# A change to a kernel

A Trainium2 kernel in Tile for eight cores. Each change is traced through the code before it is run; then its result is given, and at the end why.

## The inputs

From the reference program:

~~~python
D_MODEL = 1024
BATCH = 1
SEQ = 1024
DEPTH = 1
ATTN_HEADS = 8
HEAD_DIM = 64
KV_GROUPS = 2
HEADS_PER_GROUP = ATTN_HEADS // KV_GROUPS
ATTN_DIM = ATTN_HEADS * HEAD_DIM
KV_DIM = KV_GROUPS * HEAD_DIM
N_NSA_BRANCHES = 3
CMP_BLOCK = 32
CMP_STRIDE = 16
CMP_HIDDEN = 2 * HEAD_DIM
SLC_BLOCK = 64
N_SELECT = 16
WINDOW = 512
Q_BLOCK = 64
FORCE_BONUS = 1000.0
RWKV_HEADS = 8
RWKV_HEAD_DIM = 64
RWKV_DIM = RWKV_HEADS * RWKV_HEAD_DIM
W_LORA = 64
A_LORA = 64
G_LORA = 128
RWKV_MIX_DIM = 3 * RWKV_DIM + W_LORA + A_LORA + G_LORA
N_BRANCHES = 2
D_FF = 4 * D_MODEL
NSA_DIM = ATTN_DIM + 6 * KV_DIM + N_NSA_BRANCHES * ATTN_HEADS
PROJ_DIM = NSA_DIM + RWKV_MIX_DIM + N_BRANCHES * D_MODEL
RMS_EPS = 1e-6
GN_EPS = 64e-5
NEG_INF = -1e30
kernel_name = "nsa_rwkv7_gated_hybrid"
~~~

The reference program's inputs, by name, type and shape, before any split over the cores:

~~~text
x: bfloat16 [1, 1024, 1024]
mix_norm: bfloat16 [1, 1024]
w_in: bfloat16 [1, 1024, 5144]
q_gain: bfloat16 [1, 64]
k_gain: bfloat16 [1, 3, 64]
cmp_pos: bfloat16 [1, 2, 32, 64]
cmp_w1: bfloat16 [1, 2, 2048, 128]
cmp_w2: bfloat16 [1, 2, 128, 64]
w_attn_branch: bfloat16 [1, 512, 1024]
tok_mix: bfloat16 [1, 1792]
w0: bfloat16 [1, 512]
w_lora_up: bfloat16 [1, 64, 512]
a0: bfloat16 [1, 512]
a_lora_up: bfloat16 [1, 64, 512]
g_lora_up: bfloat16 [1, 128, 512]
k_k: bfloat16 [1, 512]
k_a: bfloat16 [1, 512]
r_k: bfloat16 [1, 8, 64]
ln_x_w: bfloat16 [1, 512]
ln_x_b: bfloat16 [1, 512]
w_rwkv_branch: bfloat16 [1, 512, 1024]
w_out: bfloat16 [1, 1024, 1024]
ffn_norm: bfloat16 [1, 1024]
w_ffn_up: bfloat16 [1, 1024, 4096]
w_ffn_down: bfloat16 [1, 4096, 1024]
~~~

## The kernel

This version passes the check below.

~~~python
import contextlib
import math
import ml_dtypes
import numpy as np
import concourse.bass as bass
from concourse import mybir
ALL = ("core_a", "core_b", "hbm")
F32 = mybir.dt.float32
BF16 = mybir.dt.bfloat16
F16 = mybir.dt.float16
ACT = mybir.ActivationFunctionType
ALU = mybir.AluOpType
AX = mybir.AxisListType
GROUP = [list(range(8))]
NEG = -1.0e30
DECAY = math.exp(-0.5)
SMALL_M = -1.0e7
def input_shard_spec():
    return {
        "x": (None, ALL, None),
        "w_lora_up": (None, None, ALL),
        "a_lora_up": (None, None, ALL),
        "g_lora_up": (None, None, ALL),
        "w0": (None, ALL),
        "a0": (None, ALL),
        "k_k": (None, ALL),
        "k_a": (None, ALL),
        "ln_x_w": (None, ALL),
        "ln_x_b": (None, ALL),
        "r_k": (None, ALL, None),
    }
def _constants():
    i = np.arange(128)
    t, s = np.meshgrid(i, i)
    row, col = s, t
    c = {}
    c["ident"] = np.eye(128)
    c["diag_qk"] = np.where(col <= row, 0.0, NEG)
    c["edge_qk"] = np.where(col > row, 0.0, NEG)
    c["diag_kq"] = np.where(row <= col, 0.0, NEG)
    c["edge_kq"] = np.where(row > col, 0.0, NEG)
    a = np.zeros((128, 2, 128))
    a[:, 0] = row < col
    a[:, 1] = row <= col
    c["amask"] = a.reshape(128, 256)
    m0 = (row // 2 == col // 2) & (row > col)
    c["level0"] = m0.T.astype(float)
    lv = np.zeros((128, 6, 64))
    for l in range(1, 7):
        b = 1 << l
        m = (row // (2 * b) == col // (2 * b)) & (row // b > col // b)
        lv[:, l - 1] = m.reshape(128, 64 // b, 2, b)[:, :, 0].reshape(128, 64)
    c["levels"] = lv.reshape(128, 384)
    blk = np.zeros((128, 128))
    blk[:64, :64] = 1
    blk[64:, 64:] = 1
    c["blockones"] = blk
    c["centre"] = np.eye(128) - blk / 64
    n = np.arange(64)
    q = np.arange(1024)
    ok = (16 * n[None, :] + 31 <= q[:, None]) & (n[None, :] < 63)
    m = np.where(ok, 0.0, NEG)
    c["cmp_qk"] = m.reshape(8, 128, 64).transpose(1, 0, 2).reshape(128, 512)
    e2 = np.zeros((128, 64))
    e2[:64] = np.eye(64)
    e2[64:] = np.eye(64)
    c["eye64"] = e2
    names = ["ident", "blockones"] + [k for k in c if k not in ("ident", "blockones")]
    off, o = {}, 0
    for k in names:
        off[k] = (o, c[k].shape[1])
        o += c[k].shape[1]
    return np.concatenate([c[k] for k in names], 1).astype(ml_dtypes.bfloat16), off
def kernel(tc, ins, outs):
    nc = tc.nc
    out = outs[0]
    PE, V, A, G, SY = nc.tensor, nc.vector, nc.scalar, nc.gpsimd, nc.sync
    def mm(o, l, r, start=True, stop=True):
        return PE.matmul(o, lhsT=l, rhs=r, start=start, stop=stop, skip_group_check=True)
    pid = nc.partition_id()
    cdata, coff = _constants()
    ctab = nc.inline_tensor(cdata, name="ctab")
    st = contextlib.ExitStack()
    with st:
        cp = st.enter_context(tc.tile_pool(name="cp", bufs=1))
        bg = st.enter_context(tc.tile_pool(name="bg", bufs=4))
        ps2 = st.enter_context(tc.tile_pool(name="ps2", bufs=2, space=bass.MemoryType.PSUM))
        ps1 = st.enter_context(tc.tile_pool(name="ps1", bufs=3, space=bass.MemoryType.PSUM))
        pso = st.enter_context(tc.tile_pool(name="pso", bufs=1, space=bass.MemoryType.PSUM))
        wks = contextlib.ExitStack()
        wk = wks.enter_context(tc.tile_pool(name="wk", bufs=1))
        def PO(shape, dt=F32):
            return pso.tile(shape, dt, tag="po", name="po")
        NOSYNC = mybir.DependencyInfo(mybir.DependencyClass.NoSync, mybir.DependencyReason.DATA)
        tabs = [[], []]
        def tab(n, inst):
            if n:
                for e in tabs[0]:
                    tc.add_manual_dep(inst.ins, e.ins.name, NOSYNC, reason="table order")
            else:
                tabs[0].append(inst)
            return inst
        def P1(shape, dt=F32):
            return ps1.tile(shape, dt, tag="p1", name="p1")
        def P2(shape, dt=F32):
            return ps2.tile(shape, dt, tag="p2", name="p2")
        def T(name, shape, dt, pool=None):
            return (pool or cp).tile(shape, dt, name=name)
        A.preload_act_table_set("abs_reciprocal_sqrt_and_small")
        w_in = ins["w_in"][0]
        ph1 = contextlib.ExitStack()
        phL = contextlib.ExitStack()
        pL = phL.enter_context(tc.tile_pool(name="phL", bufs=1, side="right"))
        p1p = ph1.enter_context(tc.tile_pool(name="ph1", bufs=1))
        xo = T("xo", [128, 1024], BF16)
        SY.dma_start(out=xo[:], in_=ins["x"][0])
        mnb = T("mnb", [128, 8], BF16)
        A.dma_start(out=mnb[:], in_=ins["mix_norm"][0].rearrange("(k p) -> p k", p=128))
        cst = T("cst", [128, cdata.shape[1]], BF16)
        A.dma_start(out=cst[:, 0:256], in_=ctab[:, 0:256])
        lw = T("lw", [128, 64], BF16)
        A.dma_start(out=lw[0:64, :], in_=ins["w_lora_up"][0])
        A.dma_start(out=lw[64:128, :], in_=ins["a_lora_up"][0])
        lg = T("lg", [128, 64], BF16)
        A.dma_start(out=lg[:], in_=ins["g_lora_up"][0])
        def C(k):
            o, n = coff[k]
            return cst[:, o:o + n]
        mkt = T("mkt", [1, 8], F32)
        marks = []
        SYNC = mybir.DependencyInfo(mybir.DependencyClass.Sync, mybir.DependencyReason.DATA)
        def mark():
            trig = [i for i in nc.cur_bb.bb.instructions if "HostgenTrigger" in type(i).__name__ or "HostgenTrigger" in str(i)][-1]
            with tc.issue_after(trig):
                m = G.memset(mkt[:, len(marks):len(marks) + 1], 0.0)
            marks.append(m)
        def hold(dma):
            tc.add_manual_dep(dma.ins, marks[-1].ins.name, SYNC, reason="after the exchange")
        wv = w_in.rearrange("(kt p) c -> p kt c", p=128)
        wL = p1p.tile([128, 8, 256], BF16, name="wL", tag="wL")
        SY.dma_start(out=wL[:], in_=wv[:, :, 2840:3096])
        wR = p1p.tile([128, 8, 256], BF16, name="wR", tag="wR")
        for j in (1, 0, 2):
            SY.dma_start(out=wR[:, :, 64 * j:64 * j + 64], in_=wv[:, :, bass.ds(pid * 64 + 1304 + 512 * j, 64)])
        SY.dma_start(out=wR[:, :, 192:256], in_=wv[:, :, bass.ds(pid * 64, 64)])
        def col(ap):
            return ap.rearrange("(p o) -> p o", o=1)
        lo64 = slice(0, 64)
        NV = 40
        vb = T("vb", [128, NV], BF16)
        vf = T("vf", [128, NV], F32)
        w2 = T("w2", [128, 2, 64], BF16)
        pos = T("pos", [32, 2, 64], BF16)
        rows = T("rows", [128, 3, 64], BF16)
        mnf = T("mnf", [128, 8], F32)
        epst = T("epst", [128, 4], F32)
        V.memset(epst[:, 0:1], 1e-6)
        V.memset(epst[:, 1:2], -0.5)
        V.memset(epst[:, 2:3], 8.0 * math.log(2.0))
        V.tensor_copy(out=mnf[:], in_=mnb[:])
        q3 = [T("q%d" % b, [128, 1024], F16) for b in range(3)]
        ksT = T("ksT", [128, 1024], F16)
        kwT = T("kwT", [128, 1024], F16)
        kcT = T("kcT", [128, 64], F16)
        mu = ins["tok_mix"][0]
        SY.dma_start(out=vb[lo64, 22:24], in_=ins["k_gain"][0, 1:3].rearrange("a c -> c a"))
        SY.dma_start(out=vb[64:128, 21:22], in_=col(ins["q_gain"][0]))
        SY.dma_start(out=vb[lo64, 16:19], in_=mu[0:1536].rearrange("(j c) -> c j", c=512)[bass.ds(pid * 64, 64), :])
        def vec(j, r=slice(0, 128)):
            return vf[r, j:j + 1]
        def rsqrt(o, i):
            G.tensor_tensor(out=o, in0=i, in1=epst[0:i.shape[0], 1:2].to_broadcast(list(i.shape)), op=ALU.pow)
        identh = T("identh", [128, 128], F16)
        V.tensor_copy(out=identh[:], in_=C("ident"))
        onesh = T("onesh", [128, 128], F16)
        ssq = T("ssq", [128, 2], F32)
        scr = p1p.tile([128, 1024], BF16, name="scr", tag="scr")
        A.activation(scr[:], xo[:], ACT.Square, accum_out=ssq[:, 0:1])
        ssq_ = tab(0, A.activation(ssq[:, 1:2], ssq[:, 0:1], ACT.Abs_reciprocal_sqrt, scale=1.0 / 1024, bias=epst[:, 0:1]))
        with tc.issue_after(ssq_.ins):
            ld = A.dma_start
            ld(out=vb[:, 19:21], in_=mu[1536:1792].rearrange("(k p) -> p k", p=128))
            for j, k in enumerate(["w0", "a0", "k_k", "k_a"]):
                ld(out=vb[lo64, 24 + j:25 + j], in_=col(ins[k][0]))
            ld(out=vb[lo64, 28:29], in_=col(ins["r_k"][0].flatten()))
        dg = T("dg", [128, 128], F16, p1p)
        V.tensor_scalar(out=dg[:], in0=C("ident"), scalar1=ssq[:, 1:2], scalar2=None, op0=ALU.mult)
        uo = [T("uo%d" % h, [128, 4, 128], F16, p1p) for h in range(2)]
        wKV = p1p.tile([128, 8, 768], BF16, name="wKV", tag="wKV")
        sqk_ = T("sqk_", [128, 256], F16, p1p)
        rsk = T("rsk", [128, 256], F32, p1p)
        gk = T("gk", [128, 2, 3, 128], F16, pL)
        lo_ = T("lo_", [128, 2, 128], F16, p1p)
        kvR = T("kvR", [128, 8, 2, 3, 128], F16, pL)
        w1 = T("w1", [128, 32, 128], BF16, pL)
        wG = T("wG", [128, 8, 260], BF16, pL)
        uT = [T("uT%d" % h, [128, 8, 4, 128], F16, pL) for h in range(2)]
        for h in range(2):
            pt = P1([128, 4, 128])
            for k in range(4):
                mm(pt[:, k, :], xo[:, (4 * h + k) * 128:(4 * h + k + 1) * 128], dg[:])
            uo_ = V.tensor_tensor(out=uo[h][:], in0=pt[:], in1=mnf[:, 4 * h:4 * h + 4].unsqueeze(2).to_broadcast([128, 4, 128]), op=ALU.mult)
            with tc.collective(replica_groups=GROUP, shared_outs=[uT[h][:]], sems=1, stream="u%d" % h) as cc:
                (rv,) = cc.sems
                cc.remote_dma_broadcast_einops(uT[h][:], uo[h][:], remote_sem=rv, repeat="R p k t -> S p R k t")
                cc.wait_inc(rv, 16, acquire=[uT[h][:]])
        with tc.issue_after(uo_.ins):
            gv = nc.vector.partition_id() // 4
            gvt = T("gvt", [1, 1], F32)
            V.tensor_copy(out=gvt[:], in_=epst[0:1, bass.ds(gv, 1)])
            V.tensor_copy(out=onesh[:], in_=C("blockones"))
            hi64 = slice(64, 128)
            for t_ in (ksT, kwT, *q3):
                V.memset(t_[hi64, :], 0.0)
            V.memset(kcT[:], 0.0)
            for t_ in (ksT, kwT, kcT):
                V.memset(t_[64:66, :], 256.0)
        lor = T("lor", [128, 2, 1026], F16, p1p)
        G.memset(lor[:, :, 0:2], 0.0)
        pl = P1([128, 2, 128])
        for j in range(2):
            for kt in range(8):
                mm(pl[:, j, :], wL[:, kt, 128 * j:128 * j + 128], uo[kt // 4][:, kt % 4, :], kt == 0, kt == 7)
        A.activation(lo_[:], pl[:], ACT.Copy)
        lview = lor[:, :, 2:1026].rearrange("p j (r t) -> p j r t", t=128)
        with tc.collective(replica_groups=GROUP, shared_outs=[lview], sems=1, stream="l") as cc:
            (rv,) = cc.sems
            cc.remote_dma_broadcast_einops(lview, lo_[:], remote_sem=rv, repeat="R p j t -> S p j R t")
            cc.wait_inc(rv, 16, acquire=[lview])
        mark()
        with tc.issue_after(uo_.ins):
            V.tensor_copy(out=vb[64:128, 16:19], in_=vb[0:64, 16:19])
            V.tensor_copy(out=vb[64:128, 24:29], in_=vb[0:64, 24:29])
            V.tensor_copy(out=vb[64:128, 22:24], in_=vb[0:64, 22:24])
            V.tensor_copy(out=vf[:, 16:21], in_=vb[:, 16:21])
            V.tensor_copy(out=vf[:, 24:29], in_=vb[:, 24:29])
            V.tensor_copy(out=vf[:, 22:24], in_=vb[:, 22:24])
            V.tensor_scalar(out=vf[:, 29:34], in0=vb[:, 16:21], scalar1=-1.0, scalar2=1.0, op0=ALU.mult, op1=ALU.add)
            V.tensor_scalar(out=vf[:, 34:36], in0=vb[:, 24:26], scalar1=0.5, scalar2=None, op0=ALU.mult)
            V.tensor_scalar(out=vf[:, 36:37], in0=vb[:, 27:28], scalar1=0.5, scalar2=None, op0=ALU.mult)
            V.tensor_scalar(out=vf[:, 37:38], in0=vb[:, 27:28], scalar1=-0.5, scalar2=1.0, op0=ALU.mult, op1=ALU.add)
            V.tensor_scalar(out=vf[64:128, 38:39], in0=vb[64:128, 21:22], scalar1=0.125, scalar2=None, op0=ALU.mult)
        hold(SY.dma_start(out=wKV[:], in_=wv[:, :, 512:1280]))
        for d, n, o in [(0, 128, pid * 128 + 3096), (128, 128, pid * 128 + 4120), (256, 3, pid * 3 + 1280)]:
            hold(SY.dma_start(out=wG[:, :, d:d + n], in_=wv[:, :, bass.ds(o, n)]))
        hold(SY.dma_start(out=vb[:, 8:16], in_=ins["ffn_norm"][0].rearrange("(k p) -> p k", p=128)))
        hold(SY.dma_start(out=cst[:, 256:], in_=ctab[:, 256:]))
        hold(SY.dma_start(out=w2[:], in_=ins["cmp_w2"][0].rearrange("c h d -> h c d")))
        hold(SY.dma_start(out=pos[:], in_=ins["cmp_pos"][0].rearrange("c j d -> j c d")))
        hold(SY.dma_start(out=rows[:, 0, :], in_=ins["k_gain"][0, 0].partition_broadcast(128)))
        hold(SY.dma_start(out=rows[:, 1, :], in_=ins["ln_x_w"][0].partition_broadcast(128)))
        hold(SY.dma_start(out=rows[:, 2, :], in_=ins["ln_x_b"][0].partition_broadcast(128)))
        for c in range(2):
            hold(SY.dma_start(out=w1[64 * c:64 * c + 64], in_=ins["cmp_w1"][0, c].rearrange("(j d) h -> d j h", d=64)))
        pw = P1([128, 512])
        for _ in range(13):
            mm(pw[:], onesh[:], uo[1][:])
        def proj(c0):
            p = P2([128, 1024])
            for kh in range(2):
                for h in range(2):
                    for kt in range(4 * kh, 4 * kh + 4):
                        mm(p[:, 512 * h:512 * h + 512], wR[:, kt, c0:c0 + 128],
                           uT[kh][:, 4 * h:4 * h + 4, kt % 4, :], kt == 0, kt == 7)
            return p
        psh = {}
        for nm in ("r", "k", "v"):
            psh[nm] = T("sh_" + nm, [128, 514], F16, p1p)
        mix = {}
        def mixup(j, nm):
            s = psh[nm]
            G.memset(s[0:64, 0:2], 0.0)
            V.tensor_copy(out=s[64:128, 1:2], in_=s[0:64, 513:514])
            m = T("m_" + nm, [128, 512], F16, wk)
            V.tensor_scalar(out=m[:], in0=s[:, 2:514], scalar1=vec(29 + j), scalar2=None, op0=ALU.mult)
            V.scalar_tensor_tensor(out=m[:], in0=s[:, 1:513], scalar=vec(16 + j), in1=m[:], op0=ALU.mult, op1=ALU.add)
            mix[nm] = m
        p0 = proj(0)
        def evac(nm, p, r):
            for h in range(2):
                A.activation(psh[nm][64 * h:64 * h + 64, 2:514], p[r, 512 * h:512 * h + 512], ACT.Copy)
        evac("k", p0, slice(64, 128))
        mixup(1, "k")
        sq = T("sqk", [128, 512], BF16, wk)
        A.activation(sq[:], mix["k"][:], ACT.Square, scale=vec(26))
        pk = P1([128, 512])
        mm(pk[:], C("blockones"), sq[:])
        rn = T("rn", [128, 512], F32, wk)
        V.tensor_scalar(out=rn[:], in0=pk[:], scalar1=1e-24, scalar2=None, op0=ALU.max)
        tab(0, A.activation(rn[:], rn[:], ACT.Abs_reciprocal_sqrt))
        lm = []
        def lomix(j):
            m = T("ml%d" % j, [128, 1024], F16, wk)
            V.tensor_scalar(out=m[:], in0=lor[:, j, 2:1026], scalar1=vec(32 + j), scalar2=None, op0=ALU.mult)
            V.scalar_tensor_tensor(out=m[:], in0=lor[:, j, 1:1025], scalar=vec(19 + j), in1=m[:], op0=ALU.mult, op1=ALU.add)
            lm.append(m)
        lomix(0)
        p = proj(128)
        w5 = wKV[:].rearrange("p k (a v g c) -> p k a v g c", a=3, v=2, g=2)
        pk4 = P1([128, 4, 128])
        for a_, o in enumerate((256, 512, 0, 128)):
            for kt in range(8):
                mm(pk4[:, a_, :], wKV[:, kt, o:o + 128], uo[kt // 4][:, kt % 4, :], kt == 0, kt == 7)
        rq = slice(64, 128)
        sq = p1p.tile([128, 1024], F16, name="sqq", tag="scr")
        A.activation(sq[rq, :], p[rq, :], ACT.Square, scale=0.125)
        rs_t = p1p.tile([128, 1024], F32, name="rs_t", tag="wL")
        for h in range(2):
            pm = P1([128, 512])
            mm(pm[rq, :], onesh[rq, rq], sq[rq, 512 * h:512 * h + 512])
            tab(0, A.activation(rs_t[rq, 512 * h:512 * h + 512], pm[rq, :], ACT.Abs_reciprocal_sqrt, bias=epst[rq, 0:1]))
        A.activation(sqk_[:], pk4[:, 0:2].rearrange("p g t -> p (g t)"), ACT.Square, scale=0.125)
        pm = P1([128, 256])
        mm(pm[:], onesh[:], sqk_[:])
        tab(0, A.activation(rsk[:], pm[:], ACT.Abs_reciprocal_sqrt, bias=epst[:, 0:1]))
        pvv = P1([128, 2, 2, 64])
        for kt in range(8):
            mm(pvv[:], uo[kt // 4][:, kt % 4, :], w5[:, kt, 1:3, 1, :, :], kt == 0, kt == 7)
        tab(1, A.activation(lm[0][0:64, :], lm[0][0:64, :], ACT.Tanh))
        za, aa = T("zw", [128, 512], F32, wk), T("za", [128, 512], F16, wk)
        for j, dst in enumerate((za, aa)):
            pz = P1([128, 512])
            r = slice(64 * j, 64 * j + 64)
            for h in range(2):
                mm(pz[64 * h:64 * h + 64, :], lw[r, :], lm[0][r, 512 * h:512 * h + 512])
            tab(1, A.activation(dst[:], pz[:], ACT.Tanh, scale=0.5, bias=vec(34 + j)))
        for a_ in range(2):
            ra = slice(64 * a_, 64 * a_ + 64)
            for g in range(2):
                rg = slice(64 * g, 64 * g + 64)
                V.scalar_tensor_tensor(out=gk[ra, g, 0, :], in0=pk4[rg, a_, :], scalar=vec(22 + a_, rg),
                                       in1=rsk[rg, 128 * a_:128 * a_ + 128], op0=ALU.mult, op1=ALU.mult)
                V.tensor_copy(out=gk[ra, g, 1, :], in_=pk4[rg, 2 + a_, :])
        for a_ in range(2):
            V.tensor_copy(out=gk[:, :, 2, 64 * a_:64 * a_ + 64], in_=pvv[:, a_])
        with tc.collective(replica_groups=GROUP, shared_outs=[kvR[:]], sems=1, stream="k") as cc:
            (rv,) = cc.sems
            cc.remote_dma_broadcast_einops(kvR[:], gk[:], remote_sem=rv, repeat="R p g a t -> S p R g a t")
            cc.wait_inc(rv, 16, acquire=[kvR[:]])
        evac("r", p0, slice(0, 64))
        mixup(0, "r")
        evac("v", p, slice(0, 64))
        mixup(2, "v")
        vt = T("vt", [128, 8, 2, 65], F16)
        kv = T("kv", [128, 1024], F16, wk)
        G.memset(vt[:, :, :, 64:65], 1.0)
        own = lambda r, a_: kvR[r, :, bass.ds(gv, 1), a_, :].squeeze(2)
        t8 = lambda ap: ap.rearrange("p (r t) -> p r t", t=128)
        rkv_sel = []
        rkv_sel.append(lambda: V.tensor_copy(out=t8(kv[:]), in_=own(slice(0, 128), 1)))
        rkv_sel.append(lambda: V.tensor_copy(out=t8(ksT[0:64, :]), in_=own(slice(0, 64), 0)))
        rkv_sel.append(lambda: V.tensor_copy(out=t8(kwT[0:64, :]), in_=own(slice(64, 128), 0)))
        rkv_sel.append(lambda: V.tensor_copy(out=vt[:, :, :, 0:64], in_=own(slice(0, 128), 2).rearrange("p r (a c) -> p r a c", a=2)))
        ldc = wk.tile([128, 4, 129], F32, name="ldc", tag="d1")
        V.memset(ldc[:, :, 0:1], 0.0)
        v3 = lambda t: t[:].rearrange("p (a b) -> p a b", a=4)
        f2 = lambda t: t[:].rearrange("p a b -> p (a b)")
        V.tensor_scalar(out=ldc[:, :, 1:129], in0=v3(za), scalar1=-0.5 * DECAY, scalar2=-0.5 * DECAY, op0=ALU.mult, op1=ALU.add)
        cm = wk.tile([128, 4, 129], F32, name="cm", tag="d0")
        V.memset(cm[:], 1.0)
        V.memset(cm[:, :, 0:1], 0.0)
        L = wk.tile([128, 4, 129], F32, name="L", tag="d2")
        anc_s = V.tensor_tensor_scan(out=f2(L), data0=f2(cm), data1=f2(ldc), initial=0.0, op0=ALU.mult, op1=ALU.add)
        lmid = T("lmid", [128, 4, 1], F32, wk)
        V.tensor_copy(out=lmid[:], in_=L[:, :, 64:65])
        V.tensor_tensor(out=L[:], in0=L[:], in1=lmid[:].to_broadcast([128, 4, 129]), op=ALU.subtract)
        Ep, En = wk.tile([128, 4, 129], F32, name="Ep", tag="d0"), wk.tile([128, 4, 129], F32, name="En", tag="d1")[:, :, 0:128]
        tab(1, A.activation(Ep[:], L[:], ACT.Exp))
        tab(1, A.activation(En, L[:, :, 1:129], ACT.Exp, scale=-1.0))
        lomix(1)
        V.scalar_tensor_tensor(out=q3[0][0:64, :], in0=p[rq, :], scalar=vec(38, rq),
                               in1=rs_t[rq, :], op0=ALU.mult, op1=ALU.mult)
        for b in (1, 2):
            G.tensor_copy(out=q3[b][0:64, :], in_=q3[0][0:64, :])
        fc = T("fc", [128, 4], F32, wk)
        lm2 = T("lm2", [128, 4], F32, wk)
        V.memset(lm2[:], 0.0)
        V.tensor_copy(out=lm2[:, 0:3], in_=lmid[:, 1:4, 0])
        V.tensor_copy(out=lm2[0:64, 3:4], in_=lmid[64:128, 0, :])
        V.tensor_tensor(out=fc[:], in0=lm2[:], in1=L[:, :, 128], op=ALU.add)
        anc_a = tab(1, A.activation(fc[:], fc[:], ACT.Exp))
        gts = T("gts", [128, 8, 3], F32)
        sgs = T("sgs", [128, 8, 2, 128], F16, pL)
        def gate(b):
            p = P2([128, 8, 128])
            for h in range(2):
                hs4 = slice(4 * h, 4 * h + 4)
                for kt in range(8):
                    mm(p[:, hs4, :], wG[:, kt, 128 * b:128 * b + 128], uT[kt // 4][:, hs4, kt % 4, :], kt == 0, kt == 7)
                tab(1, A.activation(sgs[:, hs4, b, :], p[:, hs4, :], ACT.Tanh, scale=0.5))
        gate(0)
        gate(1)
        pt = PO([128, 8, 3])
        for i in range(8):
            for kt in range(8):
                mm(pt[:, i, :], uT[kt // 4][:, i, kt % 4, :], wG[:, kt, 256:259], kt == 0, kt == 7)
        tab(1, A.activation(gts[:], pt[:], ACT.Tanh, scale=0.5))
        sg = T("sg", [128, 8, 2, 128], F16)
        with tc.collective(replica_groups=GROUP, shared_outs=[sg[:]], sems=1, stream="g") as cc:
            (rv,) = cc.sems
            cc.remote_dma_broadcast_einops(sg[:], sgs[:], remote_sem=rv, rearrange="R p S b t -> S p R b t")
            cc.wait_inc(rv, 16, acquire=[sg[:]])
        mark()
        tail = False
        def wload(src, pool=None):
            t_ = (pool or bg).tile([128, 8, 1024], BF16, tag="big", name="big")
            d_ = SY.dma_start(out=t_[:], in_=src)
            if tail or pool is None:
                hold(d_)
            if tail:
                tc.add_manual_dep(d_.ins, m_b.ins.name, SYNC, reason="after the exchange")
            return t_
        kt8 = lambda ap: ap.rearrange("(kt p) c -> p kt c", p=128)
        wab = bg.tile([128, 8, 1024], BF16, tag="big", name="big")
        hold(SY.dma_start(out=wab[:, 0:4, :], in_=kt8(ins["w_attn_branch"][0])))
        hold(SY.dma_start(out=wab[:, 4:8, :], in_=kt8(ins["w_rwkv_branch"][0])))
        wo = wload(kt8(ins["w_out"][0]))
        up_src = lambda j: kt8(ins["w_ffn_up"][0])[:, :, 1024 * j:1024 * j + 1024]
        dn_src = lambda j: kt8(ins["w_ffn_down"][0][1024 * j:1024 * j + 1024, :])
        wup = [wload(up_src(j)) for j in range(2)]
        tab(1, A.activation(lm[1][:], lm[1][:], ACT.Tanh, scale=0.5))
        V.tensor_scalar(out=lm[1][:], in0=lm[1][:], scalar1=0.5, scalar2=0.5, op0=ALU.mult, op1=ALU.add)
        gT = T("gT", [128, 8, 64], F16, wk)
        pg = P1([128, 8, 64])
        for i in range(8):
            mm(pg[:, i, :], lm[1][:, i * 128:(i + 1) * 128], lg[:])
        A.activation(gT[:], pg[:], ACT.Copy)
        ph1.close()
        ph2 = contextlib.ExitStack()
        rk = ph2.enter_context(tc.tile_pool(name="rk", bufs=1, reuse_waits="tile"))
        pha = contextlib.ExitStack()
        ident = C("ident")
        def R(name, shape, dt):
            return rk.tile(shape, dt, name=name)
        rec = [T("rec%d" % b, [128, 8, 64], BF16) for b in range(2)]
        def a2a(dst, src, stream):
            with tc.collective(replica_groups=GROUP, shared_outs=[dst[:]], sems=1, stream=stream) as cc:
                (rv,) = cc.sems
                inc = cc.remote_dma_broadcast_einops(dst[:], src[:], remote_sem=rv, rearrange="R p S f -> S p R f")
                cc.wait_inc(rv, 16, acquire=[dst[:]])
        def branch(b, pool):
            pt = pool([128, 4, 128], BF16)
            rv = rec[b][:].rearrange("p a b -> p (a b)")
            for k in range(4):
                PE.transpose(pt[:, k, :], rv[:, 128 * k:128 * k + 128], ident)
            yT = T("yT%d" % b, [128, 4, 128], BF16)
            V.tensor_copy(out=yT[:], in_=pt[:])
            for n in range(2):
                p = pool([128, 4, 128])
                for m in range(4):
                    for k in range(4):
                        mm(p[:, m, :], wab[:, 4 * b + k, 512 * n + 128 * m:512 * n + 128 * m + 128], yT[:, k, :], k == 0, k == 3)
                ms = slice(4 * n, 4 * n + 4)
                if b == 0:
                    V.scalar_tensor_tensor(out=mga[:, ms, :], in0=sg[:, ms, 0, :], scalar=1.0, in1=p[:], op0=ALU.add, op1=ALU.mult)
                else:
                    V.scalar_tensor_tensor(out=mgb[:, ms, :], in0=sg[:, ms, 1, :], scalar=1.0, in1=p[:], op0=ALU.add, op1=ALU.mult)
                    V.tensor_tensor(out=mT[:, ms, :], in0=mgb[:, ms, :], in1=mga[:, ms, :], op=ALU.add)
        kk = rn
        V.scalar_tensor_tensor(out=kk[:], in0=mix["k"][:], scalar=vec(26), in1=rn[:], op0=ALU.mult, op1=ALU.mult)
        km = R("km", [128, 512], F16)
        sa = R("sa", [128, 512], F32)
        V.tensor_scalar(out=km[:], in0=aa[:], scalar1=vec(36), scalar2=vec(37), op0=ALU.mult, op1=ALU.add)
        V.tensor_tensor(out=km[:], in0=km[:], in1=mix["k"][:], op=ALU.mult)
        AR = R("AR", [128, 4, 2, 128], BF16)
        V.scalar_tensor_tensor(out=sa[:], in0=aa[:], scalar=1.0, in1=kk[:], op0=ALU.add, op1=ALU.mult)
        V.scalar_tensor_tensor(out=AR[:, :, 0, :], in0=v3(kk), scalar=-1.0, in1=Ep[:, :, 0:128], op0=ALU.mult, op1=ALU.mult)
        Bt = R("Bt", [128, 4, 128], BF16)
        V.scalar_tensor_tensor(out=Bt[:], in0=v3(sa), scalar=0.5, in1=En, op0=ALU.mult, op1=ALU.mult)
        V.tensor_tensor(out=AR[:, :, 1, :], in0=v3(mix["r"]), in1=Ep[:, :, 1:129], op=ALU.mult)
        Kt = R("Kt", [128, 4, 128], BF16)
        anc_v = V.tensor_tensor(out=Kt[:], in0=v3(km), in1=En, op=ALU.mult)
        with tc.issue_after(anc_v.ins):
            V.tensor_copy(out=vf[:, 8:16], in_=vb[:, 8:16])
        rr = R("rr", [128, 512], F16)
        rkb = R("rkb", [128, 4, 128], BF16)
        G.tensor_scalar(out=rr[:], in0=mix["r"][:], scalar1=vec(28), scalar2=None, op0=ALU.mult)
        G.tensor_tensor(out=f2(rkb), in0=km[:], in1=rr[:], op=ALU.mult)
        kvs = [f() for f in rkv_sel]
        amask = C("amask").rearrange("p (a b) -> p a b", a=2)
        AM = R("AM", [128, 8, 4, 128], BF16)
        lev = C("levels").rearrange("p (l t) -> p l t", l=6)
        X = rk.tile([128, 8, 128], F16, name="X")
        XT = rk.tile([128, 8, 128], F16, name="XT")
        tb = lambda ap, n: ap.unsqueeze(1).to_broadcast([128, n, ap.shape[-1]])
        def y1():
            t_ = rk.tile([128, 8, 128], F16, name="Y1", tag="Y1", bufs=2)
            G.memset(t_[:], 0.0)
            return t_
        Y1s = [y1(), y1()]
        masks = []
        for g in range(2):
            gs = slice(4 * g, 4 * g + 4)
            for c in range(4 * g, 4 * g + 4):
                h, j = divmod(c, 4)
                r = slice(64 * h, 64 * h + 64)
                pa = P1([128, 4, 128])
                ar = AR[r, j, :, :].rearrange("p a b -> p (a b)")
                mm(pa[:, 0:2, :].rearrange("p a b -> p (a b)"), Bt[r, j, :], ar)
                am_pe = mm(pa[:, 2:4, :].rearrange("p a b -> p (a b)"), Kt[r, j, :], ar)
                am_ = V.tensor_tensor(out=AM[:, c, 0:2], in0=pa[:, 0:2], in1=amask[:, 0:2], op=ALU.mult)
                if True:
                    for k_ in kvs:
                        tc.add_manual_dep(am_.ins, k_.ins.name, NOSYNC, reason="keys first")
                A.activation(AM[:, c, 2:4], pa[:, 2:4], ACT.Copy)
                masks.append(c)
            V.tensor_tensor(out=XT[:, gs], in0=AM[:, gs, 0, :], in1=tb(C("level0"), 4), op=ALU.mult)
            V.tensor_tensor(out=XT[:, gs], in0=XT[:, gs], in1=tb(identh[:], 4), op=ALU.add)
            px = P1([128, 4, 128], F16)
            for c in range(4):
                PE.transpose(px[:, c, :], XT[:, 4 * g + c, :], identh[:])
            A.activation(X[:, gs], px[:], ACT.Copy)
        for c in masks:
            G.tensor_tensor(out=AM[:, c, 2:4], in0=AM[:, c, 2:4], in1=amask[:, 0:2], op=ALU.mult)
        def level(l):
            b = 1 << l
            Y1 = Y1s[l - 1] if l < 3 else y1()
            half = lambda t, c, o: t[:, c, :].rearrange("p (n e b) -> p n e b", e=2, b=b)[:, :, o, :]
            halves = lambda t, gs, o: t[:, gs, :].rearrange("p c (n e b) -> p (c n) e b", e=2, b=b)[:, :, o, :]
            pk_ = lambda p: p[:].rearrange("p c (n b) -> p (c n) b", b=b)
            pc_ = lambda p, c: p[:, c, :].rearrange("p (n b) -> p n b", b=b)
            for g in range(2):
                gs = slice(4 * g, 4 * g + 4)
                p = P1([128, 4, 64])
                for c in range(4):
                    mm(pc_(p, c), AM[:, 4 * g + c, 0, :], half(X, 4 * g + c, 0))
                v4 = lambda ap: ap.rearrange("p c (n b) -> p c n b", b=b)
                V.tensor_tensor(out=Y1[:, gs, :].rearrange("p c (n e b) -> p c n e b", e=2, b=b)[:, :, :, 0, :], in0=v4(p[:]),
                                in1=v4(tb(lev[:, l - 1, :], 4)), op=ALU.mult)
                p = P1([128, 4, 64])
                for c in range(4):
                    mm(pc_(p, c), Y1[:, 4 * g + c, :], half(XT, 4 * g + c, 1))
                if l < 6:
                    p2 = P1([128, 4, 64])
                    for c in range(4):
                        mm(pc_(p2, c), XT[:, 4 * g + c, :], half(Y1, 4 * g + c, 0), True, False)
                        mm(pc_(p2, c), identh[:], half(X, 4 * g + c, 0), False, True)
                V.tensor_tensor(out=halves(XT, gs, 1), in0=halves(XT, gs, 1), in1=pk_(p), op=ALU.add)
                if l < 6:
                    A.activation(halves(X, gs, 0), pk_(p2), ACT.Copy)
        level(1)
        vb16 = R("vb16", [128, 512], BF16)
        G.tensor_copy(out=vb16[:], in_=mix["v"][:])
        TM = {}
        for nm, src in (("K", lambda j: Kt[:, j, :]), ("B", lambda j: Bt[:, j, :]),
                        ("A", lambda j: AR[:, j, 0, :]), ("V", lambda j: vb16[:, 128 * j:128 * j + 128])):
            pt = P1([128, 4, 128], BF16)
            for j in range(4):
                PE.transpose(pt[:, j, :], src(j), ident)
            if nm == "A":
                TM["AAV"] = R("AAV", [128, 8, 2, 64], BF16)
                for h in range(2):
                    V.tensor_copy(out=TM["AAV"][:, 4 * h:4 * h + 4, 0, :], in_=pt[:, :, 64 * h:64 * h + 64])
            else:
                TM[nm] = R("tm" + nm, [128, 8, 64], BF16)
                for h in range(2):
                    A.activation(TM[nm][:, 4 * h:4 * h + 4, :], pt[:, :, 64 * h:64 * h + 64], ACT.Copy)
        AAV = TM["AAV"]
        pt = P1([128, 4, 128])
        for j in range(4):
            mm(pt[:, j, :], vb16[:, 128 * j:128 * j + 128], C("centre"))
        TM["Vc"] = R("tmVc", [128, 8, 64], BF16)
        for h in range(2):
            A.activation(TM["Vc"][:, 4 * h:4 * h + 4, :], pt[:, :, 64 * h:64 * h + 64], ACT.Copy)
        pb = P1([128, 8])
        for j in range(4):
            mm(pb[:, 2 * j:2 * j + 2], rkb[:, j, :], C("blockones")[:, 0:128:64])
        bon = R("bon", [128, 2, 4], F32)
        V.tensor_copy(out=bon[:].rearrange("p h j -> p j h"), in_=pb[:].rearrange("p (j h) -> p j h", h=2))
        level(2)
        p = P1([128, 8, 64])
        for c in range(8):
            mm(p[:, c, :], AM[:, c, 2, :], TM["Vc"][:, c, :])
        A.activation(AAV[:, :, 1, :], p[:], ACT.Copy)
        for l in range(3, 7):
            level(l)
        GH = R("GH", [128, 8, 2, 64], BF16)
        for g in range(2):
            p = P1([128, 4, 128])
            for c in range(4):
                mm(p[:, c, :], XT[:, 4 * g + c, :], AAV[:, 4 * g + c].rearrange("p a b -> p (a b)"))
            gho, ghi = GH[:, 4 * g:4 * g + 4].rearrange("p c a b -> p c (a b)"), p[:]
            if g:
                A.activation(gho, ghi, ACT.Copy)
            else:
                V.tensor_copy(out=gho, in_=ghi)
        pQ, pP, pR = P1([128, 4, 64]), P1([128, 4, 64]), P1([128, 4, 128])
        cr = lambda c: (slice(64 * (c // 4), 64 * (c // 4) + 64), c % 4)
        for c in range(8):
            r, j = cr(c)
            mm(pQ[r, j, :], TM["K"][:, c, :], TM["Vc"][:, c, :], True, False)
            mm(pQ[r, j, :], TM["B"][:, c, :], GH[:, c, 1, :], False, True)
        mm(pP[:], ident, C("eye64").unsqueeze(1).to_broadcast([128, 4, 64]), True, False)
        for c in range(8):
            r, j = cr(c)
            mm(pP[r, j, :], GH[:, c, 0, :], TM["B"][:, c, :], False, True)
        mm(pR[:], ident, AR[:, :, 1, :], True, False)
        for c in range(8):
            r, j = cr(c)
            mm(pR[r, j, :], GH[:, c, 0, :], AM[:, c, 1, :], False, True)
        fQ = R("fQ", [128, 4, 64], F32)
        V.tensor_tensor(out=fQ[:], in0=pQ[:], in1=fc[:].unsqueeze(2).to_broadcast([128, 4, 64]), op=ALU.mult)
        PT = R("PT", [128, 4, 64], BF16)
        A.activation(PT[:], pP[:], ACT.Copy)
        RG = R("RG", [128, 4, 128], BF16)
        A.activation(RG[:], pR[:], ACT.Copy)
        bc = lambda t, n=8: t.unsqueeze(2).to_broadcast([128, n, 64])
        row8 = lambda k: rows[:, k, :].unsqueeze(1).to_broadcast([128, 8, 64])
        wg = R("wg", [128, 8, 64], F16)
        G.tensor_tensor(out=wg[:], in0=gT[:], in1=row8(1), op=ALU.mult)
        bv = wk.tile([128, 8, 64], F32, name="bv", tag="d2")
        G.tensor_tensor(out=bv[:], in0=TM["V"][:], in1=bc(bon[:].rearrange("p h j -> p (h j)")), op=ALU.mult)
        G.tensor_tensor(out=bv[:], in0=bv[:], in1=row8(2), op=ALU.add)
        G.tensor_tensor(out=bv[:], in0=bv[:], in1=gT[:], op=ALU.mult)
        yc = wk.tile([128, 8, 64], F32, name="yc", tag="d0")
        ysq = wk.tile([128, 8, 64], F32, name="ysq", tag="d1")
        var = R("var", [128, 8], F32)
        ybb = R("ybb", [128, 8, 64], BF16)
        def out_half(h):
            r = slice(64 * h, 64 * h + 64)
            py = P1([128, 4, 64])
            for j in range(4):
                c = 4 * h + j
                mm(py[:, j, :], AM[:, c, 1, :], GH[:, c, 1, :], True, False)
                mm(py[:, j, :], AM[:, c, 3, :], TM["Vc"][:, c, :], False, c == 0)
                if c:
                    mm(py[:, j, :], RG[r, j, :], Z[r, j, :], False, True)
            g = slice(4 * h, 4 * h + 4)
            A.activation(ysq[:, g], py[:], ACT.Square)
            V.tensor_tensor(out=yc[:, g], in0=py[:], in1=wg[:, g], op=ALU.mult)
            V.tensor_reduce(out=var[:, g], in_=ysq[:, g], axis=AX.X, op=ALU.add)
            V.tensor_scalar(out=var[:, g], in0=var[:, g], scalar1=1.0 / 64, scalar2=64e-5, op0=ALU.mult, op1=ALU.add)
            rsqrt(var[:, g], var[:, g])
            V.tensor_tensor(out=yc[:, g], in0=yc[:, g], in1=bc(var[:, g], 4), op=ALU.mult)
            V.tensor_tensor(out=ybb[:, g], in0=yc[:, g], in1=bv[:, g], op=ALU.add)
        Z = R("Z", [128, 4, 64], BF16)
        G.memset(Z[0:64, 0, :], 0.0)
        for c in range(7):
            r, j = cr(c)
            r2, j2 = cr(c + 1)
            if c == 0:
                V.tensor_copy(out=Z[r2, j2, :], in_=fQ[r, j, :])
                continue
            pz = P1([128, 64])
            mm(pz[r, :], PT[r, j, :], Z[r, j, :])
            V.scalar_tensor_tensor(out=Z[r2, j2, :], in0=pz[r, :], scalar=fc[r, j:j + 1], in1=fQ[r, j, :],
                                   op0=ALU.mult, op1=ALU.add)
            if c == 4:
                out_half(0)
        out_half(1)
        a2a(rec[1], ybb, "b")
        mark()
        m_b = marks[-1]
        kcmp = T("kcmp", [64, 64], F16)
        vc1 = T("vc1", [64, 65], F16)
        V.memset(vc1[:], 0.0)
        V.memset(vc1[:, 64:65], 1.0)
        V.memset(kcmp[:], 0.0)
        hid = T("hid", [128, 2, 63], F16)
        hb = T("hb", [128, 2], F32)
        posT = T("posT", [128, 32], BF16)
        pp = PO([128, 32], BF16)
        PE.transpose(pp[:], pos[:].rearrange("j c d -> j (c d)"), C("ident")[0:32, 0:32])
        V.tensor_copy(out=posT[:], in_=pp[:])
        kvw = kv[:].rearrange("p (n s) -> p s n", s=16)
        ph = PO([128, 2, 64])
        for c in range(2):
            r = slice(64 * c, 64 * c + 64)
            pc_ = ph[:, c, :]
            for j in range(32):
                mm(pc_[:, 0:63], w1[r, j, :], kvw[r, j % 16, j // 16:j // 16 + 63], j == 0, j == 31)
            for j in range(32):
                mm(pc_[:, 63:64], w1[r, j, :], posT[r, j:j + 1], j == 0, j == 31)
            V.tensor_copy(out=hb[:, c:c + 1], in_=pc_[:, 63:64])
            h0 = T("h0%d" % c, [128, 63], F32, wk)
            h1 = T("h1%d" % c, [128, 63], F32, wk)
            V.tensor_scalar(out=h0[:], in0=pc_[:, 0:63], scalar1=hb[:, c:c + 1], scalar2=None, op0=ALU.add)
            V.scalar_tensor_tensor(out=h1[:], in0=h0[:], scalar=0.044715, in1=h0[:], op0=ALU.mult, op1=ALU.mult)
            V.scalar_tensor_tensor(out=h1[:], in0=h1[:], scalar=1.0, in1=h0[:], op0=ALU.add, op1=ALU.mult)
            tab(1, A.activation(h1[:], h1[:], ACT.Tanh, scale=math.sqrt(2.0 / math.pi)))
            V.scalar_tensor_tensor(out=hid[:, c, :], in0=h1[:], scalar=1.0, in1=h0[:], op0=ALU.add, op1=ALU.mult)
        phL.close()
        bg2 = st.enter_context(tc.tile_pool(name="bg2", bufs=1, side="right", reuse_waits="tile"))
        at = pha.enter_context(tc.tile_pool(name="at", bufs=1, side="right", reuse_waits="tile"))
        wup.append(wload(up_src(2), bg2))
        mx = T("mx", [128, 3, 8], F32)
        m2 = T("m2", [128, 3, 8, 2], F16, at)
        q0 = q3[0]
        def finish_max(b):
            V.tensor_scalar(out=mx[:, b, :], in0=mx[:, b, :], scalar1=SMALL_M, scalar2=-1.0 / 256, op0=ALU.max, op1=ALU.mult)
            V.tensor_copy(out=m2[:, b, :, 0], in_=mx[:, b, :])
            V.tensor_tensor(out=m2[:, b, :, 1], in0=mx[:, b, :], in1=m2[:, b, :, 0], op=ALU.subtract)
            p = P2([128, 1024])
            for i in range(8):
                mm(p[64:66, i * 128:(i + 1) * 128], m2[:, b, i, :], identh[:])
            A.activation(q3[b][64:66, :], p[64:66, :], ACT.Copy)
        def max_slc(i):
            qi = q0[:, i * 128:(i + 1) * 128]
            w = (i + 1) * 128
            p = P2([128, 1024])
            for n in range(0, w, 512):
                e = min(n + 512, w)
                mm(p[:, n:e], qi, ksT[:, n:e])
            mm(p[:, i * 128:w], ident, C("diag_qk"), False, True)
            V.tensor_reduce(out=mx[:, 1, i:i + 1], in_=p[:, 0:w], axis=AX.X, op=ALU.max)
        def max_win(i):
            qi = q0[:, i * 128:(i + 1) * 128]
            lo = max(0, i - 4)
            n0 = (i + 1 - lo)
            p = P2([128, 1024])
            for a0 in range(0, n0, 4):
                a1 = min(a0 + 4, n0)
                mm(p[:, a0 * 128:a1 * 128], qi, kwT[:, (lo + a0) * 128:(lo + a1) * 128])
            mm(p[:, (n0 - 1) * 128:n0 * 128], ident, C("diag_qk"), False, True)
            if i >= 4:
                mm(p[:, 0:128], ident, C("edge_qk"), False, True)
            V.tensor_reduce(out=mx[:, 2, i:i + 1], in_=p[:, 0:n0 * 128], axis=AX.X, op=ALU.max)
        def max_cmp():
            p = PO([128, 8, 64])
            mm(p[:].rearrange("p a b -> p (a b)"), ident, C("cmp_qk"), True, False)
            for i in range(8):
                mm(p[:, i, :], q0[:, i * 128:(i + 1) * 128], kcT[:], False, i == 7)
            V.tensor_reduce(out=mx[:, 0, :], in_=p[:], axis=AX.X, op=ALU.max)
        V.tensor_scalar(out=gts[:], in0=gts[:], scalar1=0.5, scalar2=0.5, op0=ALU.mult, op1=ALU.add)
        ya = T("ya", [128, 8, 64], F32, at)
        yab = T("yab", [128, 8, 64], BF16)
        scl = T("scl", [128, 8], F32)
        pts = {}
        def expo(b, j):
            p = P2([128, 1024])
            if b == 0:
                for n in range(2):
                    mm(p[0:64, 512 * n:512 * n + 512], kcT[:], q3[0][:, 512 * n:512 * n + 512])
                for i in range(8):
                    mm(p[0:64, 128 * i:128 * i + 128], C("cmp_qk")[:, 64 * i:64 * i + 64], ident, False, True)
                pt = at.tile([128, 1024], F16, name="ptc")
                A.activation(pt[0:63, :], p[0:63, :], ACT.Exp)
            else:
                kT = ksT if b == 1 else kwT
                hi = 8 if b == 1 else min(8, j + 5)
                w = (hi - j) * 128
                for n in range(0, w, 512):
                    e = min(n + 512, w)
                    mm(p[:, n:e], kT[:, j * 128:(j + 1) * 128], q3[b][:, j * 128 + n:j * 128 + e])
                mm(p[:, 0:128], ident, C("diag_kq"), False, True)
                if b == 2 and hi == j + 5:
                    mm(p[:, 512:640], ident, C("edge_kq"), False, True)
                pt = at.tile([128, (8 - j) * 128], F16, name="pt%d" % j, tag="pt%d" % j)
                A.activation(pt[:, 0:w], p[:, 0:w], ACT.Exp)
            pts[b, j] = pt
        def weigh(b, g):
            po = PO([128, 4, 65])
            for i4 in range(4):
                i = 4 * g + i4
                if b == 0:
                    mm(po[:, i4, :], pts[0, 0][0:63, i * 128:(i + 1) * 128], vc1[0:63, :])
                else:
                    lo = 0 if b == 1 else max(0, i - 4)
                    for j in range(lo, i + 1):
                        mm(po[:, i4, :], pts[b, j][:, (i - j) * 128:(i - j + 1) * 128], vt[:, j, b - 1, :],
                           j == lo, j == i)
            gs = slice(4 * g, 4 * g + 4)
            sc = at.tile([128, 4, 1], F32, name="sc", tag="sc", bufs=4)
            V.tensor_scalar(out=sc[:], in0=po[:, :, 64:65], scalar1=1e-30, scalar2=None, op0=ALU.max)
            V.reciprocal(out=sc[:], in_=sc[:])
            V.tensor_tensor(out=sc[:], in0=sc[:], in1=gts[:, gs, b:b + 1], op=ALU.mult)
            scb = sc[:].to_broadcast([128, 4, 64])
            if b == 1:
                V.tensor_tensor(out=ya[:, gs, :], in0=po[:, :, 0:64], in1=scb, op=ALU.mult)
            else:
                tmp = at.tile([128, 4, 64], F32, name="tmp", tag="tmp", bufs=2)
                V.tensor_tensor(out=tmp[:], in0=po[:, :, 0:64], in1=scb, op=ALU.mult)
                dst = yab if b == 0 else ya
                G.tensor_tensor(out=dst[:, gs, :], in0=ya[:, gs, :], in1=tmp[:], op=ALU.add)
        for i in range(8):
            max_slc(i)
        finish_max(1)
        pc = PO([64, 2, 64])
        for c in range(2):
            mm(pc[0:63, c, :], hid[:, c, :], w2[:, c, :])
        kf = T("kf", [64, 64], F32)
        sk = T("sk", [64, 2], F32)
        V.tensor_scalar(out=kf[0:63, :], in0=pc[0:63, 0, :], scalar1=0.5, scalar2=None, op0=ALU.mult)
        V.tensor_scalar(out=vc1[0:63, 0:64], in0=pc[0:63, 1, :], scalar1=0.5, scalar2=None, op0=ALU.mult)
        junk = T("junk", [64, 64], F32)
        A.activation(junk[0:63, :], kf[0:63, :], ACT.Square, accum_out=sk[0:63, 0:1])
        V.tensor_scalar(out=sk[0:63, 0:1], in0=sk[0:63, 0:1], scalar1=1.0 / 64, scalar2=1e-6, op0=ALU.mult, op1=ALU.add)
        rsqrt(sk[0:63, 1:2], sk[0:63, 0:1])
        V.scalar_tensor_tensor(out=kcmp[0:63, :], in0=kf[0:63, :], scalar=sk[0:63, 1:2],
                               in1=rows[0:63, 0, :], op0=ALU.mult, op1=ALU.mult)
        pk = PO([64, 64], F16)
        PE.transpose(pk[:], kcmp[:], identh[0:64, 0:64])
        V.tensor_copy(out=kcT[0:64, :], in_=pk[:])
        for i in range(8):
            max_win(i)
            expo(1, i)
            if i == 3:
                weigh(1, 0)
        finish_max(2)
        weigh(1, 1)
        max_cmp()
        finish_max(0)
        for j in range(8):
            expo(2, j)
            if j == 3:
                weigh(2, 0)
        expo(0, 0)
        weigh(2, 1)
        for g in range(2):
            weigh(0, g)
        a2a(rec[0], yab, "a")
        mark()
        mga = T("mga", [128, 8, 128], F32)
        branch(0, PO)
        pha.close()
        ph2.close()
        wks.close()
        dn = st.enter_context(tc.tile_pool(name="dn", bufs=2, reuse_waits="tile"))
        tl = st.enter_context(tc.tile_pool(name="tl", bufs=1, reuse_waits="tile"))
        tail = True
        wup.append(wload(up_src(3), dn))
        wdn = [wload(dn_src(0), dn)]
        wdn += [wload(dn_src(j)) for j in range(1, 4)]
        def TL(name, shape, dt):
            return tl.tile(shape, dt, name=name)
        mgb = TL("mgb", [128, 8, 128], F32)
        mT = TL("mT", [128, 8, 128], BF16)
        branch(1, P1)
        x1 = TL("x1", [128, 1024], F32)
        x1b = TL("x1b", [128, 1024], BF16)
        hT = TL("hT", [128, 8, 128], BF16)
        p = P2([128, 1024])
        hs = TL("hs", [128, 4], F32)
        junk2 = TL("junk2", [128, 512], BF16)
        for kh in range(2):
            for n in range(2):
                for k in range(4 * kh, 4 * kh + 4):
                    mm(p[:, 512 * n:512 * n + 512], mT[:, k, :], wo[:, k, 512 * n:512 * n + 512], k == 0, k == 7)
        for n in range(2):
            ns = slice(512 * n, 512 * n + 512)
            V.scalar_tensor_tensor(out=x1b[:, ns], in0=p[:, ns], scalar=0.5, in1=xo[:, ns], op0=ALU.mult, op1=ALU.add)
            pt = P1([128, 4, 128], BF16)
            for k in range(4):
                PE.transpose(pt[:, k, :], x1b[:, 512 * n + 128 * k:512 * n + 128 * k + 128], ident)
            V.tensor_tensor(out=hT[:, 4 * n:4 * n + 4], in0=pt[:],
                            in1=vf[:, 8 + 4 * n:12 + 4 * n].unsqueeze(2).to_broadcast([128, 4, 128]), op=ALU.mult)
        for n in range(2):
            ns = slice(512 * n, 512 * n + 512)
            V.scalar_tensor_tensor(out=x1[:, ns], in0=p[:, ns], scalar=0.5, in1=xo[:, ns], op0=ALU.mult, op1=ALU.add)
            A.activation(junk2[:], x1[:, ns], ACT.Square, accum_out=hs[:, n:n + 1])
        V.tensor_tensor(out=hs[:, 2:3], in0=hs[:, 0:1], in1=hs[:, 1:2], op=ALU.add)
        V.tensor_scalar(out=hs[:, 2:3], in0=hs[:, 2:3], scalar1=1.0 / 1024, scalar2=1e-6, op0=ALU.mult, op1=ALU.add)
        V.reciprocal(out=hs[:, 3:4], in_=hs[:, 2:3])
        act = TL("act", [128, 32, 128], BF16)
        for f4 in range(8):
            p = P1([128, 4, 128])
            for f in range(4):
                ff = 4 * f4 + f
                w = wup[ff // 8]
                o = (ff % 8) * 128
                for k in range(8):
                    mm(p[:, f, :], w[:, k, o:o + 128], hT[:, k, :], k == 0, k == 7)
            rl = tl.tile([128, 4, 128], F32, name="rl", tag="rl", bufs=2)
            A.activation(rl[:], p[:], ACT.Relu)
            V.tensor_tensor(out=act[:, 4 * f4:4 * f4 + 4], in0=rl[:], in1=rl[:], op=ALU.mult)
        c0 = 0
        for n, nw in enumerate((320, 320, 256, 128)):
            ns = slice(c0, c0 + nw)
            c0 += nw
            ev = TL("ev%d" % n, [128, 8, nw], BF16)
            fo = TL("fo%d" % n, [128, nw], BF16)
            p = P1([128, nw])
            for k in range(32):
                mm(p[:], act[:, k, :], wdn[k // 8][:, k % 8, ns], k == 0, k == 31)
            V.scalar_tensor_tensor(out=fo[:], in0=p[:], scalar=hs[:, 3:4], in1=x1[:, ns], op0=ALU.mult, op1=ALU.add)
            with tc.collective(replica_groups=GROUP, shared_outs=[ev[:]], sems=1, stream="f%d" % n) as cc:
                (rv,) = cc.sems
                cc.remote_dma_broadcast_einops(ev[:], fo[:], remote_sem=rv, repeat="R p f -> S p R f")
                cc.wait_inc(rv, 16, acquire=[ev[:]])
            SY.dma_start(out=out[0].rearrange("(r p) c -> p r c", p=128)[:, :, ns], in_=ev[:])
~~~

## The check

Each version is built for the chip and then run in the instruction-level simulator with its race detector on. The run must end, and the outputs must be finite and agree with the reference within bounds. A version can fail by a data race, a semaphore race, a deadlock, NaN or inf, wrong values, a read of memory that it has not written, or a refusal by the build. The simulator fills memory that was never written with NaN and refuses most reads of bytes that still belong to an earlier tile. Tile gives a tile its slot at its first write; tiles of one tag take their slots in the order in which the code first writes them, while other ready work may be reordered; a deadlock over slots is found when the kernel is built.

## Change 1, to the kernel above

~~~diff
--- before.py
+++ after.py
@@ -770,8 +770,8 @@
             else:
                 tmp = at.tile([128, 4, 64], F32, name="tmp", tag="tmp", bufs=2)
                 V.tensor_tensor(out=tmp[:], in0=po[:, :, 0:64], in1=scb, op=ALU.mult)
-                dst = yab if b == 0 else ya
-                G.tensor_tensor(out=dst[:, gs, :], in0=ya[:, gs, :], in1=tmp[:], op=ALU.add)
+                dst, eng = (ya, G) if b == 0 else (yab, V)
+                eng.tensor_tensor(out=dst[:, gs, :], in0=ya[:, gs, :], in1=tmp[:], op=ALU.add)
         for i in range(8):
             max_slc(i)
         finish_max(1)
@@ -791,23 +791,24 @@
         pk = PO([64, 64], F16)
         PE.transpose(pk[:], kcmp[:], identh[0:64, 0:64])
         V.tensor_copy(out=kcT[0:64, :], in_=pk[:])
+        max_cmp()
         for i in range(8):
             max_win(i)
             expo(1, i)
+            if i == 2:
+                finish_max(0)
             if i == 3:
                 weigh(1, 0)
         finish_max(2)
+        expo(0, 0)
         weigh(1, 1)
-        max_cmp()
-        finish_max(0)
         for j in range(8):
             expo(2, j)
+            if j < 2:
+                weigh(0, j)
             if j == 3:
                 weigh(2, 0)
-        expo(0, 0)
         weigh(2, 1)
-        for g in range(2):
-            weigh(0, g)
         a2a(rec[0], yab, "a")
         mark()
         mga = T("mga", [128, 8, 128], F32)
~~~

### Trace

1. The hunks, in order.
   - Hunk 1, `weigh`: branch 0 now adds into `ya` on GpSimd; branch 2 now writes `yab` on VectorE. Buffers are `ya`, `yab`, `tmp` (tag "tmp", bufs=2).
   - Hunk 2: `max_cmp()` moves ahead of the window loop (tag "po", one bank). `finish_max(0)` moves to i == 2 (tag "p2", `mx`, `m2`, `q3[0][64:66]`). `expo(0, 0)` moves after `finish_max(2)` (`ptc`). `weigh(0, j)` moves into j = 0, 1. No semaphore or shape changes.

2. Is `yab` complete and correctly summed? Branch 1 writes `ya` first: g=0 at i == 3, g=1 after `finish_max(2)`. Then `weigh(0, 0)` at j=0 and `weigh(0, 1)` at j=1 do `ya = ya + tmp`. Then `weigh(2, 0)` at j=3 and `weigh(2, 1)` after the loop write `yab = ya + tmp`. Each half of `yab` gets all three terms before `a2a(rec[0], yab, "a")`. The last writer is now V instead of G, on tracked tiles.

3. New operands: G reads `ya` and `tmp`, both F32 in SBUF, and writes `ya` in place at identical addresses. V reads the same two from partition 0 and writes BF16 SBUF. Neither add touches PSUM, so the Trainium skill's ban on GpSimd in PSUM is respected.

4. Does `tmp` deadlock with two slots? Writes go w(0,0) to slot 0, w(0,1) to slot 1, w(2,0) to slot 0, w(2,1) to slot 1. The third waits for G's add in w(0,0), which needs only V's earlier multiply and `ya` from `weigh(1, 0)`. All of that precedes it in code. `sc` has four slots for six uses; its fifth waits only for w(1,0).

5. The "po" slot order is now pc, pk, max_cmp, w(1,0), w(1,1), w(0,0), w(0,1), w(2,0), w(2,1). `max_cmp` needs pk's reader `V.tensor_copy(out=kcT[0:64, :], in_=pk[:])`, which also supplies `kcT`. Each later user waits on the V reads of its predecessor, with no backward edge. "p2" users each have one evacuation, and `expo(0, 0)` evacuates into its own `ptc`. `expo(2, 0)` reuses tag "pt0" after `weigh(1, 1)`, its last reader, which is still written before it.

6. Are inputs ready at the moved reads? `vc1[0:63, 0:64]` is filled before the loop, and `gts` before that. `pts[0, 0]` is set by `expo(0, 0)` before j=0. `mx[:, 0, :]` is written by `max_cmp` before `finish_max(0)`. At j=3, `weigh(2, 0)` uses `pts[2, 0..3]`, all written.

7. The delicate point: `q0 = q3[0]`, and `finish_max(0)` ends with `A.activation(q3[b][64:66, :], p[64:66, :], ACT.Copy)`. Until then those rows are zero. `max_win` multiplies `qi` over all 128 rows against `kwT`, whose rows 64:66 hold 256. Trips i = 0, 1, 2 read zeros (the write waits for these reads); trips 3 to 7 read the new values. There each score becomes s - mcmp(q), mcmp being that query's compressed maximum. So `mx[:, 2, 3:8]` holds mwin - mcmp instead of mwin. `max_slc` and `max_cmp` have already run and are untouched.

8. Does that alter the output? `finish_max(2)` loads -(mwin - mcmp)/256 into `q3[2]`, so `expo(2, j)` gives exp(s - mwin + mcmp). That factor exp(mcmp) is constant per query. `weigh` divides by column 64 of the same accumulated product, since `vt[..., 64]` is 1, so it cancels. A fault needs F16 overflow in `pt` (above 65504, mcmp above about 11.1) or heavy underflow.

9. How large is mcmp? `q` is rms-normalised with factor 0.125 and `k` is rms-normalised, so by Cauchy-Schwarz |s| is at most 8 times the gains, and typical maxima are a few units. exp(3) is about 20; exp(8) is about 2981. The gain values are not printed; near one there is no overflow. Fully masked queries (q < 31) would carry +1e7, but they lie in tile i=0, whose `max_win(0)` reads before the write. Every query from 384 on has valid blocks, so mcmp there is an ordinary score.

10. `expo(0, 0)` and `expo(1, i)`: the first wants the new rows in `q3[0]`, the second uses `q3[1]`; neither changes in value.

11. Weighing: no cycle, unwritten read or illegal operand appears. The riskiest access is `max_win(3..7)` reading the modified `q0`. It is closed by the normalisation `V.reciprocal(out=sc[:], in_=sc[:])`, with gain size as the remaining risk (finite range of F16). The forecast is a pass.

Verdict before the run: it passes the check (chance of passing: 85 in 100).

### Result

The version produced NaN or inf.

~~~text
concourse.bass_interp.WorkerFailure: Worker process crashed during simulation: 1 (exit code 1), 2 (exit code 1), 3 (exit code 1), 4 (exit code 1), 5 (exit code 1), 6 (exit code 1), 7 (exit code 1), 8 (exit code 1)
Worker 1 raised bass_rust.NonfiniteError: dt.float32@p2_1566_set:[[1024, 128], [1, 640]]_acted has 2482 nonfinite elements, 3.02978515625%
(The other workers' errors are in this exception's `raised`, and on stderr.)
~~~

## Trying a fix

Steps 7 and 8 found it; step 9 dismissed it. The [128, 640] `_acted` read of `p2`, 2482 elements nonfinite, is likely `expo(2, j)`, j 0 to 3, overflowing F16 from exp(mcmp). `max_win` needs queries with zero rows 64:66; `q3[2]` supplies them and keeps `finish_max(0)` early.

~~~diff
--- before.py
+++ after.py
@@ -705,5 +705,5 @@
             V.tensor_reduce(out=mx[:, 1, i:i + 1], in_=p[:, 0:w], axis=AX.X, op=ALU.max)
         def max_win(i):
-            qi = q0[:, i * 128:(i + 1) * 128]
+            qi = q3[2][:, i * 128:(i + 1) * 128]
             lo = max(0, i - 4)
             n0 = (i + 1 - lo)
~~~

`q3[2]` holds the same 64 query rows as `q3[0]`, and its rows 64:66 stay zero until `finish_max(2)`, written after every `max_win`. The window maxima are then true ones, so visible exponents are at most about zero. Its upper rows are memset, so nothing unwritten is read; no tile or slot is added. The remaining risk is a fault hidden in the moved `yab` and `ya` adds, which the trace makes unlikely. Chance of passing: 88 in 100.

The patched version passed the check.

The pass confirms that the early row write was the fault, though not the size of mcmp; the patched version was not run on a chip. "overflowing F16" goes beyond the message, which names a float32 tile, so the limit that applied stays open. The patch cures the fault and gives up no part of the change; `max_win` now waits for the GpSimd copy into `q3[2]`. Calling `finish_max(0)` after the window loop would also mend it.

## Why change 1 failed

The deciding rule is in the code: the row maximum must be subtracted before `ACT.Exp`, because the division in `weigh` comes after it. Before the change, `finish_max(0)` followed every `max_win`, so each read zero rows.

On a chip (not run) the recorded maximum is just as wrong. The Trainium skill's page on activation LUTs gives exp of +Inf as +Inf; the value for a finite score above the limit is left open here.

The trace in hindsight. Step 7 found the real mechanism. Step 8 was right that "A fault needs F16 overflow in `pt`" or heavy underflow, but its "so it cancels" holds only while the exponentials stay in range: `A.activation(pt[:, 0:w], p[:, 0:w], ACT.Exp)` runs before `V.reciprocal(out=sc[:], in_=sc[:])`.

Step 9 dismissed that overflow by assuming gains near one, although its own bound is "at most 8 times the gains" and `q_gain` and `k_gain` are inputs without a printed range. Step 11 called the normalisation the closing line, which a line after the overflow cannot be.

The printed code warned of this: `finish_max` spends two fp16 terms per query on carrying the maximum more exactly than one term would, and each branch has its own `q3[b]`, so that one branch's rows stay out of another's scores. The patched version extends that separation to the window maximum.

To carry over. When a change moves the write of a softmax's max-correction rows, check every later read of that tile by another branch's maximum. A later normalisation does not excuse a wrong maximum, because the exponential can overflow first.
